# A change to a kernel

A Trainium2 kernel in raw Bass. Each change is traced through the code before it is run; then its result is given, and at the end why.

## The inputs

From the reference program:

~~~python
D_MODEL = 1024
BATCH = 1
SEQ = 512
DEPTH = 1
GROUP_HEADS = 4
HEAD_DIM = 64
GROUP_WIDTH = GROUP_HEADS * HEAD_DIM
N_GROUPS = 4
D_MIX = N_GROUPS * GROUP_WIDTH
IN_SIZES = (GROUP_WIDTH, GROUP_WIDTH, GROUP_WIDTH, GROUP_WIDTH, GROUP_HEADS, GROUP_HEADS, GROUP_WIDTH, GROUP_WIDTH, GROUP_WIDTH, GROUP_WIDTH, GROUP_WIDTH, GROUP_WIDTH, GROUP_WIDTH, GROUP_WIDTH, GROUP_WIDTH, GROUP_WIDTH)
N_IN = sum(IN_SIZES)
MLSTM_F_OFFSET = 4 * GROUP_WIDTH + GROUP_HEADS
MLSTM_CHUNK = 64
HGRN_CHUNK = 64
SCONV_WIDTH = 3
MOBA_BLOCK = 256
MOBA_TOPK = 3
MOBA_QCHUNK = 32
REL_BUCKETS = 32
REL_MAX_DIST = 128
N_MEM = 256
CROSS_HEADS = 4
CROSS_HEAD_DIM = 128
CROSS_WIDTH = CROSS_HEADS * CROSS_HEAD_DIM
D_FF = 2816
FFN_CONV_WIDTH = 3
RMS_EPS = 1e-6
NEG_BIG = -1e30
DEPTH_2 = 2
A_Q_HEADS = 8
A_KV_HEADS = 2
A_GROUP = A_Q_HEADS // A_KV_HEADS
A_WINDOW = 128
A_BLOCK = 128
B_HEADS = 8
GRID_W = 64
NA_KH = 8
NA_KW = 16
RET_HEADS = 8
RET_DK = D_MODEL // RET_HEADS
RET_CHUNK = 128
def setup_inputs(seed=0):
    out = dict(first_inputs(seed))
    for name, value in second_inputs(seed + 1).items():
        if name != "x":
            out[name + "_2"] = value
    return out
def setup_inputs(seed=0):
    import zlib
    import numpy as np
    out = dict(_drawn_inputs(seed))
    spreads = {}
    factors = {'mlstm_norm': 3.037,
     'hgrn_norm': 2.92,
     'ffn_conv_b': 8.0,
     'attn_norm_e_2': 8.0,
     'q_norm_a_2': 8.0,
     'k_norm_a_2': 8.0,
     'sink_a_2': 6.083,
     'q_norm_b_2': 8.0,
     'k_norm_b_2': 8.0,
     'rpb_b_2': 8.0,
     'ret_norm_o_2': 4.645,
     'ret_gn_o_2': 8.0,
     'mlp_norm_2': 3.254}
    for name, (base, spread) in spreads.items():
        noise = np.random.default_rng([zlib.crc32(name.encode()), seed]).standard_normal(out[name].shape)
        drawn = base * np.exp(spread * noise) if base else spread * noise
        out[name] = jnp.asarray(drawn.astype(out[name].dtype))
    for name, factor in factors.items():
        out[name] = (out[name] * factor).astype(out[name].dtype)
    return out
~~~

## The kernel

This version passes the check below. Parts that the changes do not touch are left out, as marked.

~~~python
from contextlib import ExitStack
import numpy as np
import concourse.bass as bass
from concourse import mybir
F32 = mybir.dt.float32
F32R = mybir.dt.float32r
U32 = mybir.dt.uint32
ALU = mybir.AluOpType
ACT = mybir.ActivationFunctionType
AX_X = mybir.AxisListType.X
AX_XY = mybir.AxisListType.XY
P = 128
D = 1024
KT = D // P
N = 512
T = N // P
M = 256
HD = 64
G = 256
# ... lines 20 to 26 left out
U_CO = KT // 2
FF1_PARTS = (8, 8, 6)
# ... lines 29 to 53 left out
FIRST = {}
_n = 0
for _name, _count in ORDER:
    FIRST[_name] = _n
# ... lines 58 to 62 left out
FIRST_BLOCKS = (22, 23, 24, 25, 20, 21, 26, 27)
# ... lines 64 to 80 left out
CCOL = {}
# ... lines 82 to 84 left out
    CCOL[_name] = _c
# ... lines 86 to 123 left out
def build(nc, x_in, mem_in, w_in, par_in, con_in, moba_in, alibi_in, na_in, dist_in, out):
    with ExitStack() as ctx:
        def sb(name, shape, dt=F32):
            return ctx.enter_context(nc.sbuf_tensor(name, shape, dt))
        def sem(name):
            return ctx.enter_context(nc.semaphore(name))
        gemm_ps = ctx.enter_context(nc.psum_tensor("gemm_ps", [P, 2, N], F32))
        score_ps = ctx.enter_context(nc.psum_tensor("score_ps", [P, 2, N], F32))
        turn_ps = ctx.enter_context(nc.psum_tensor("turn_ps", [P, 2, N], F32))
        out_ps = ctx.enter_context(nc.psum_tensor("out_ps", [P, 2, N], F32))
        x = sb("x", [P, KT, N])
        xh = sb("xh", [P, KT, N], F32R)
        xl = sb("xl", [P, KT, N], F32R)
# ... lines 137 to 144 left out
        sq = sb("sq", [P, 2, N])
        rstd = sb("rstd", [P, N])
        tmp = sb("tmp", [P, 2, N])
        ARENA = 43 * N
        arena_at = nc.sbuf_base
# ... lines 150 to 156 stand in the diff
            a = (arena if dt is F32 else arena_r)[:, first * N:(first + blocks) * N]
            return a.rearrange("p (b n) -> p b n", n=N)
        def c_(name, w, p0=0, p1=P):
            return con[p0:p1, CCOL[name]:CCOL[name] + w]
        ident = c_("ident", P)
        ones = c_("ones", P)
        def p_(name, i, p0=0, p1=P):
            return par[p0:p1, PCOL[name] + i:PCOL[name] + i + 1]
        proj1 = region(0, W_IN_P)
        M_Q, M_K, M_V, M_O, C_B, C_C, C_H, A_Q, A_K, A_V, H_Q, H_F, H_I, H_G = range(0, W_IN_P, 2)
        MIXER_SPLITS = {8: (H_G, 6), 9: (M_O, 0), 10: (C_H, 2)}
# ... lines 168 to 206 left out
        mh, ml = y_r[:, :].rearrange("p (b n) -> p b n", n=N), region(32, 8, F32R)
        hidden = [(region(16 * s, 8, F32R), region(16 * s + 8, 8, F32R)) for s in range(2)]
# ... lines 209 to 211 left out
        def ret_unit(h):
            half = 0 if h in ODD_HEADS[0] else 1
            return FIRST[f"odd_in{half}"] + U_HEAD * (h - ODD_HEADS[half][0])
# ... lines 215 to 219 left out
        def pair_items(kind):
            items = []
            for b in range(2 if kind == "moba" else 4):
                for t in range(T):
# ... lines 224 to 227 left out
                    if kind == "moba":
                        it.update(q=proj1[:, A_Q + b, qs], k=proj1[:, A_K + b, ks], to=4 + b,
                                  bias=[moba_bias[:, 2 * b + s, (3 - t) * P:4 * P] for s in range(2)],
                                  v=[[values_moba[:, c, r] for c in range(lo, hi)] for r in heads])
                    elif kind == "window":
                        it.update(q=proj2[:, E_AQ + b, qs], k=proj2[:, E_AK, ks], to=b,
                                  bias=[alibi[:, 2 * b + s, (lo - t + 1) * P:(hi - t + 1) * P] for s in range(2)],
                                  sink=par[:, PCOL["sink"] + 2 * b:PCOL["sink"] + 2 * b + 2],
                                  v=[[values_a[:, c, s * HD:(s + 1) * HD] for c in range(lo, hi)] for s in range(2)])
                    else:
                        it.update(q=proj2[:, E_BQ + b, qs], k=proj2[:, E_BK + b, ks], to=4 + b, turned=True,
                                  bias=[na_bias[t][:, 2 * b + s, :] for s in range(2)],
# ... lines 240 to 252 left out
        mem_raw = arena[:, 28 * N:32 * N].rearrange("p (b m) -> p b m", m=M)
        mem_h = arena_r[:, 36 * N:40 * N].rearrange("p (b m) -> p b m", m=M)
        mem_l = arena_r[:, 0:4 * N].rearrange("p (b m) -> p b m", m=M)
# ... lines 256 to 261 stand in the diff
        x_in_sem = [sem(f"x_in_{b}") for b in range(KT)]
        moba_table_in = sem("moba_table_in")
        memory_in = sem("memory_in")
# ... lines 265 to 269 left out
        unit_done = sem("unit_done")
        emptied = sem("emptied")
# ... lines 272 to 278 left out
        rhs_ready = sem("rhs_ready")
        square_ready = sem("square_ready")
        square_made = sem("square_made")
# ... lines 282 to 287 stand in the diff
        turned_v = sem("turned_v")
        bias_added = sem("bias_added")
        copied_v = sem("copied_v")
# ... lines 291 to 333 left out
        def counter(eng):
            taken = {}
            def take(s, by=1):
                taken[s] = taken.get(s, 0) + by
                eng.wait_ge(s, taken[s])
            return take, taken
        @block.sync
        def _(sp):
# ... lines 342 to 344 left out
            sp.dma_start(con[:, 0:2 * P], con_in[:, 0:2 * P]).then_inc(inputs_in, 16)
# ... lines 346 to 350 left out
            sp.dma_start(con[:, 2 * P:], con_in[:, 2 * P:]).then_inc(constants_in, 16)
            with sp.Fori(1, UNITS // RING) as i:
                for k in range(RING):
                    sp.wait_ge(unit_done, RING * i + (k + 1 - RING))
                    sp.dma_start(raw[:, k, :], w_in[bass.ds((RING * i + k) * P, P), :]).then_inc(unit_in[k], 16)
            for n in range(UNITS // RING * RING, UNITS):
                sp.wait_ge(unit_done, n + 1 - RING)
# ... lines 358 to 372 left out
        def _(pe):
            take, taken = counter(pe)
            meetings, blocks_split = [0], [0]
            def meet():
                meetings[0] += 1
# ... lines 378 to 384 stand in the diff
                        pe.wait_ge(rhs_ready, fresh + kt + 1)
                    w = slice(kt * P, (kt + 1) * P)
                    pe.matmul(o, wh[:, n % RING, w], h[:, kt, 0:width], start=(kt == 0), stop=False)
                    pe.matmul(o, wh[:, n % RING, w], l[:, kt, 0:width], start=False, stop=False)
# ... lines 389 to 394 stand in the diff
            def unit(n, h, l, nkt=KT, width=N):
                pe.wait_ge(unit_split, n + 1)
                if n >= 2:
                    pe.wait_ge(emptied, n - 1)
                products(n, nkt, h, l, width)
            def begun(n, first, end, h, l):
                pe.wait_ge(unit_split, n + 1)
                pe.wait_ge(emptied, n - 1)
                o = gemm_ps[:, n % 2, :]
                for kt in range(first, end):
                    pe.wait_ge(rhs_ready, blocks_split[0] + kt + 1)
                    w = slice(kt * P, (kt + 1) * P)
# ... lines 407 to 418 stand in the diff
                while first < min(2, n0 + count):
                    unit(first, h, l, nkt, width)
                    first += 1
                rounds = (n0 + count - first) // RING
                if rounds:
                    with pe.Fori(0, rounds) as i:
                        for n in range(first, first + RING):
                            pe.wait_ge(unit_split, RING * i + (n + 1))
                            pe.wait_ge(emptied, RING * i + (n - 1))
                            products(n, nkt, h, l, width)
                for n in range(first + RING * rounds, n0 + count):
                    unit(n, h, l, nkt, width)
            def column_sum(b, width=N, bank=0):
# ... lines 432 to 440 stand in the diff
                take(square_made, KT)
                pe.matmul(turn_ps[:, 0, :], ones, sq[:, (KT - 1) % 2, :], start=False,
                          stop=True).then_inc(square_used, 2)
            def head_norm(nb):
                for b in range(nb):
                    take(square_ready)
                    w = CCOL["stat"] + NSTAT - 2 * b
                    pe.matmul(turn_ps[:, 0, :], con[:, w:w + P], sq[:, b % 2, :], start=(b == 0),
                              stop=(b == nb - 1)).then_inc(square_used, 1)
# ... lines 450 to 474 left out
            def crossed(i, first, end):
# ... lines 476 to 483 left out
            def cross_attention(items):
                groups0 = taken.get(group_used, 0)
                cq, co = FIRST["cross_q"], FIRST["co"]
                def scores(i, it):
                    if i >= 2:
                        take(exp_ready)
                    if it["first"]:
                        pe.wait_ge(emptied, cq + it["group"] + 1)
# ... lines 492 to 510 left out
                for i in range(n + 3):
# ... lines 512 to 519 left out
                    if i == n:
                        pe.wait_ge(unit_split, co + 1)
                        pe.wait_ge(emptied, co - 1)
# ... lines 523 to 534 left out
                crossed(1, 3, 4).then_inc(unit_done, 1)
# ... lines 536 to 623 left out
            def spread_one(b, rows):
                w = CCOL["pair"] + b * P
                pe.matmul(gemm_ps[:, b % 2, :], con[:, w:w + P], rows, start=True, stop=True).then_inc(spread_ready, 1)
            def mixer_stat(b):
                take(square_ready)
                w = CCOL["stat"] + NSTAT - 2 * b
                pe.matmul(gemm_ps[:, 1, :], con[:, w:w + P], y[:, 6 + b % 2, :], start=(b == 0),
                          stop=(b == 3)).then_inc(square_used, 1)
            def finish_mixers(i):
                if i == 1:
                    pe.wait_ge(emptied, later_unit(BESIDE[0]) + 1)
# ... lines 635 to 644 left out
                if i in BESIDE:
                    n = later_unit(BESIDE[i])
                    pe.wait_ge(unit_split, n + 1)
                    pe.wait_ge(emptied, n)
                    products(n, KT, xh, xl, N, bank=0)
                if i == 6:
                    pe.wait_ge(emptied, later_unit(19) + 1)
# ... lines 652 to 657 left out
            def hgrn():
# ... lines 659 to 667 left out
                def far(s):
                    q1, q2, q3 = level_kq[1][1], edge[:, 0, :], edge[:, 1, :]
                    r = slice(s * HD, (s + 1) * HD)
                    for j, i, q in ((0, 1, q1), (1, 2, q1), (2, 3, q1), (0, 2, q2), (1, 3, q2), (0, 3, q3)):
                        bank, col = (0, i * P) if j == 0 else (1, (i if j == 1 else 0) * P)
# ... lines 673 to 707 left out
            def retention(h, s):
# ... lines 709 to 722 left out
                if s == 0:
                    pe.wait_ge(emptied, ret_unit(h) + 4)
# ... lines 725 to 745 left out
                elif s == 4:
                    take(square_added)
                    pe.matmul(turn_ps[:, 0, :], ones, sq[:, 0, :], start=True, stop=True).then_inc(square_used, 1)
# ... lines 749 to 758 left out
            def memory_sum(b):
                take(square_ready)
                pe.matmul(turn_ps[:, 1, 0:M], ones, mem_sq[:, b % 2, :], start=(b == 0),
                          stop=(b == KT - 1)).then_inc(square_used, 1)
            mix = FIRST["mix"]
            for u in range(KT):
                pe.wait_ge(unit_split, mix + u + 1)
                pe.wait_ge(emptied, mix + u - 1)
                if u == 0:
                    o = gemm_ps[:, mix % 2, :]
                    order = (6, 7, 0, 1, 2, 3, 4, 5)
                    for k, kt in enumerate(order):
                        if kt < 4 or kt > 5:
                            pe.wait_ge(rhs_ready, blocks_split[0] + k + 1)
                        else:
                            pe.wait_ge(group_used, kt - 3)
                        w = slice(kt * P, (kt + 1) * P)
                        pe.matmul(o, wh[:, mix % RING, w], xh[:, kt, :], start=(k == 0), stop=False)
                        pe.matmul(o, wh[:, mix % RING, w], xl[:, kt, :], start=False, stop=False)
                        m = pe.matmul(o, wl[:, mix % RING, w], xh[:, kt, :], start=False, stop=(k == KT - 1))
                    m.then_inc(unit_done, 1)
                    blocks_split[0] += 6
                else:
                    products(mix + u, KT, xh, xl, N)
# ... lines 783 to 789 stand in the diff
                    column_sum(u - 2)
            units(FIRST["cross_q"], 1, xh, xl, fresh=True, summing=True, summed=KT - 2)
            pe.wait_ge(emptied, FIRST["memory"] + 8)
            turn_memory_values()
            unit(FIRST["cross_q"] + 1, xh, xl)
            take(copied_v, 2)
            cross_attention(cross_items())
            for n in range(FIRST["co"] + 1, FIRST["co"] + U_CO):
                pe.wait_ge(unit_split, n + 1)
                pe.wait_ge(emptied, n - 1)
                for i, o in enumerate((score_ps[:, n % 2, :], gemm_ps[:, n % 2, :])):
                    for kt in range(4):
                        w = slice((4 * i + kt) * P, (4 * i + kt + 1) * P)
# ... lines 803 to 816 stand in the diff
            head_norm(5)
            even = FIRST["even_in"]
            def neighbour_stat(b):
                take(square_ready)
                w = CCOL["stat"] + NSTAT - 2 * b
                pe.matmul(gemm_ps[:, 1, :], con[:, w:w + P], y[:, 7 + b % 2, :], start=(b == 0),
                          stop=(b == 7)).then_inc(square_used, 1)
# ... lines 824 to 833 left out
            def prepare_neighbour(i):
                if 3 <= i <= 10:
                    neighbour_stat(i - 3)
                if 1 <= i <= 12:
                    n = even + 5 + i
                    pe.wait_ge(unit_split, n + 1)
                    pe.wait_ge(emptied, n)
                    products(n, KT, xh, xl, N, bank=0)
                if i == 13:
                    take(rows_ready)
                    pe.wait_ge(emptied, even + U_EVEN_IN)
# ... lines 845 to 857 left out
            def window_part(i):
                if i in (4, 7, 10, 13):
                    k = (i - 4) // 3
                    begun(out + k // 2, 2 * (k % 2), 2 * (k % 2) + 2, xh, xl)
            pair_attention(pair_items("neighbour"), window_part)
            blocks_split[0] += 4
            meet()
# ... lines 865 to 881 stand in the diff
                        retention(h - 1, u)
                if h == RH // 2:
                    units(FIRST["odd_out0"], KT, ret_h, ret_l, fresh=True)
            out1 = FIRST["odd_out1"]
            for s in range(U_HEAD):
                retention(RH - 1, s)
                for n, at, first, end in ((out1, 0, 0, 6), (out1 + 1, 3, 0, 2), (out1 + 1, 4, 2, 6)):
                    if s == at:
                        begun(n, first, end, ret_h, ret_l)
            for n in (out1, out1 + 1):
# ... lines 892 to 901 stand in the diff
            units(FIRST["ndown3"], KT, *hidden[1], fresh=True)
            meet()
        @block.scalar
        def _(act):
            take, taken = counter(act)
# ... lines 907 to 917 left out
            def raise_to(n):
                while raised[0] <= min(n, UNITS - 1):
                    k = raised[0]
                    act.wait_ge(unit_in[k % RING], 16 * (k // RING + 1))
                    if k >= RING:
                        act.wait_ge(unit_done, k + 1 - RING)
                    act.activation(wh[:, k % RING, :], raw[:, k % RING, :], ACT.Copy).then_inc(high_split, 1)
                    raised[0] += 1
            def squares(src, nb, width=N):
                for b in range(nb):
                    if b >= 2:
# ... lines 929 to 943 stand in the diff
                    act.activation(h[:, b, 0:width], src[:, b, 0:width], ACT.Copy,
                                   scale=p_(gain, b)).then_inc(high_made, 1)
                if b >= 2:
                    if base is None:
# ... lines 948 to 963 stand in the diff
                    take(block_ready)
                    if b < count:
                        raise_to(n0 + b)
                return ready
            def head_norm(src):
                squares(src, len(src))
                act.activation(roots, turn_ps[:, 0, :], ACT.Sqrt, bias=eps[:, 0:1],
                               scale=1.0 / HD).then_inc(std_ready, 1)
# ... lines 972 to 977 left out
            def cross_attention(items):
                items0 = taken.get(item_done, 0)
                def exps(i, it):
                    take(logits_ready)
                    for s in range(2):
                        a = 8 * (i % 3) + s
                        m = act.activation(y[:, i % 3, s * M:(s + 1) * M], score_ps[:, i % 2, s * M:(s + 1) * M], ACT.Exp,
                                           bias=small[:, a:a + 1], accum_out=small[:, a + 2:a + 3])
                    m.then_inc(exp_ready, 1)
                def copies(i, it):
# ... lines 988 to 990 left out
                    act.activation(y[:, 3 + i % 2, :], turn_ps[:, i % 2, :], ACT.Identity).then_inc(probs_copied, 1)
# ... lines 992 to 1006 left out
            def pair_attention(items, whole=False, between=lambda i: None, wide=False):
                items0 = taken.get(item_done, 0)
                def exps(i, it):
                    take(logits_ready)
                    a = 12 * (i % 3)
                    for s in range(2):
                        if it["sink"] is not None:
                            act.activation(small[:, a + 4 + s:a + 5 + s], it["sink"][:, s:s + 1], ACT.Exp,
                                           bias=small[:, a + s:a + s + 1], scale=-1.0)
# ... lines 1016 to 1047 left out
            def add_bias(n, b):
                key = b in KEY_BLOCKS
                raise_to(n + 3)
                act.wait_ge(emptied, n + 1)
                act.activation(proj1[:, b, :], proj1[:, b, :], ACT.Identity, bias=p_("b_in", b),
                               scale=HD ** -0.5 if key else 1.0).then_inc(bias_added, 1)
# ... lines 1054 to 1057 left out
            def gate_logarithms():
# ... lines 1059 to 1062 left out
                act.activation(gate_b[f, :], gate_a[f, :], ACT.Ln, bias=1.0).then_inc(gate_logs, 1)
            def copy_attended(b):
                take(turned_v)
                act.activation(values_moba[:, :, b * P:(b + 1) * P],
                               turn_ps[:, 0, :].rearrange("p (t c) -> p t c", c=P), ACT.Identity).then_inc(copied_v, 1)
            def mlstm():
# ... lines 1069 to 1084 left out
                act.activation(gate_g[0:4, :], turn_ps[0:4, 1, :], ACT.Abs).then_inc(gate_fun, 1)
# ... lines 1086 to 1090 left out
            def finish_mixers(i):
# ... lines 1092 to 1097 left out
                if i == 4:
                    take(square_used, 2)
                    act.activation(y[:, 8, :], gemm_ps[:, 1, :], ACT.Sqrt, bias=eps[:, 0:1],
                                   scale=1.0 / HD).then_inc(std_ready, 1)
                if i in BESIDE:
                    add_bias(later_unit(BESIDE[i]), LATER_BLOCKS[BESIDE[i]])
                if i in MIXER_SPLITS:
                    first, to = MIXER_SPLITS[i]
                    for b in range(2):
                        take(mixer_ready)
                        act.activation(xh[:, to + b, :], proj1[:, first + b, :], ACT.Copy).then_inc(mixer_high, 1)
            def hgrn():
                first = [(FIRST["in"] + 1 + i, b) for i, b in enumerate(FIRST_BLOCKS)]
# ... lines 1111 to 1124 left out
                act.wait_ge(bias_added, len(first))
# ... lines 1126 to 1131 left out
                act.activation(small[:, 32:48], score_ps[:, 0, 0:16], ACT.Identity).then_inc(cols_ready, 1)
                def edges(b):
                    g = log_decay[:, b, :]
                    for j in range(T):
                        t = slice(j * P, (j + 1) * P)
                        act.activation(edge[:, 0, t], g[:, t], ACT.Exp, bias=g[:, (j + 1) * P - 1:(j + 1) * P],
                                       scale=-1.0)
# ... lines 1139 to 1174 left out
            def high(j):
                take(tile_weighted)
                act.activation(ret_w[0][:, j, :], tmp[:, j % 2, :], ACT.Copy).then_inc(weights_high, 1)
            def retention(h, s):
# ... lines 1179 to 1189 left out
                elif s == 3:
# ... lines 1191 to 1194 left out
                    for c in range(2):
                        act.activation(sq[:, c, :], out_ps[:, c, :], ACT.Square).then_inc(square_made, 1)
                elif s == 4:
                    take(square_used)
                    take(square_added)
                    act.activation(rstd_r[:, :], turn_ps[:, 0, :], ACT.Sqrt, bias=eps[:, 1:2],
                                   scale=1.0 / G).then_inc(ret_std, 1)
                    if h + 1 < RH:
                        make_decay()
            def mlp(name, p):
                for b in range(FF2_PARTS[p]):
                    n = FIRST[f"{name}up{p}"] + b
                    raise_to(n + 3)
                    act.wait_ge(emptied, n + 1)
                    step(act.activation(sq[:, b % 2, :], tmp[:, b % 2, :], ACT.Square))
                    act.activation(hidden[p % 2][0][:, b, :], sq[:, b % 2, :], ACT.Copy).then_inc(hidden_raw, 1)
# ... lines 1211 to 1213 left out
            def table_piece(to, src):
                act.dma_start(to, src).then_inc(layer_tables_in, 16)
            def gated():
                b = 0
                for p in range(len(FF1_PARTS)):
                    for i in range(FF1_PARTS[p]):
# ... lines 1220 to 1223 left out
                        act.activation(sq[:, b % 2, :], tmp[:, b % 2, :], ACT.Silu,
                                       bias=p_("ffn_conv_b", b)).then_inc(hidden_raw, 1)
                        b += 1
                    if p:
                        raise_past(f"fdown{p - 1}")
            act.wait_ge(inputs_in, 32)
            meet()
            def loaded(b):
# ... lines 1232 to 1238 stand in the diff
            step(act.activation(gates[0:HD, :], gates[0:HD, :], ACT.Identity, bias=p_("b_gates", 0, 0, HD)))
            gate_logarithms()
            hgrn()
            mlstm()
            pair_attention(pair_items("moba"), between=finish_mixers, wide=True)
            def memory_block(b):
                act.activation(mem_h[:, b, :], mem_raw[:, b, :], ACT.Copy,
                               scale=p_("mem_norm", b)).then_inc(high_made, 1)
# ... lines 1247 to 1253 stand in the diff
                    memory_block(2 * b + 1)
                if b == 4:
# ... lines 1256 to 1262 stand in the diff
                take(turned_v)
                act.activation(cross_v[:, :, b * M:(b + 1) * M].rearrange("p t (b c) -> p t b c", c=P),
                               out_ps[:, b, :].rearrange("p (b t c) -> p t b c", t=2, c=P),
                               ACT.Identity).then_inc(copied_v, 1)
            raise_to(FIRST["cross_q"] + 4)
# ... lines 1268 to 1275 stand in the diff
            stored_tail = stored(FIRST["fdown2"])
            def stored_and_loaded(b):
                stored_tail(b)
                if b < 6:
                    table_piece(arena[:, (23 + b) * N:(24 + b) * N], alibi_in[:, b * N:(b + 1) * N])
            def split_and_loaded(b):
# ... lines 1282 to 1288 stand in the diff
            take(proj_raw)
            head_norm([proj2[:, E_AQ + b, :] for b in range(5)])
            even = FIRST["even_in"]
            def prepare_neighbour(i):
                if 1 <= i <= 12:
                    raise_to(even + 8 + i)
                if 2 <= i <= 9:
                    b = i - 2
                    act.wait_ge(emptied, even + 6 + b + 1)
# ... lines 1298 to 1300 left out
                if i == 11:
                    take(square_used, 2)
                    act.activation(y[:, 8, :], gemm_ps[:, 1, :], ACT.Sqrt, bias=eps[:, 0:1],
                                   scale=1.0 / HD).then_inc(std_ready, 1)
                if 17 <= i <= 18:
                    copy_values([values_b[:, :, k * P:(k + 1) * P] for k in (2 * (i - 17), 2 * (i - 17) + 1)], gemm_ps)
# ... lines 1307 to 1319 stand in the diff
            act.activation(small[:, 32:48], small[:, 16:32], ACT.Ln, bias=1.0).then_inc(gate_fun, 1)
            make_decay()
            for h in range(RH):
                for u in range(U_HEAD):
                    raise_to(ret_unit(h) + u + 3)
                    if u == 4:
                        act.wait_ge(emptied, ret_unit(h) + 2)
                        act.activation(ret_qk[0], head_in[h % 2][:, 0:2, :], ACT.Copy).then_inc(keys_high, 1)
                    if u >= 4:
                        act.wait_ge(emptied, ret_unit(h) + u + 1)
                        a = head_in[h % 2][:, u, :]
                        act.activation(a, a, ACT.Silu).then_inc(proj_ready, 1)
                    if h:
                        retention(h - 1, u)
                if h == RH // 2:
# ... lines 1335 to 1341 stand in the diff
                raise_past(f"ndown{p - 1}")
            ready = stored(FIRST["ndown3"])
            for b in range(KT):
                ready(b)
# ... lines 1346 to 1349 left out
        def _(dve):
            take, taken = counter(dve)
# ... lines 1352 to 1357 left out
            def done(ins, s=dve_step):
                ins.then_inc(s, 1)
                take(s)
            def stt(o, a, scalar, b, op0, op1, s=dve_step):
                done(dve.scalar_tensor_tensor(out=o, in0=a, scalar=scalar, in1=b, op0=op0, op1=op1), s)
# ... lines 1363 to 1365 left out
            def low(src, gain, h, l, b, s=rhs_ready, width=N):
                take(high_made)
                stt(l[:, b, 0:width], src[:, b, 0:width], p_(gain, b), h[:, b, 0:width].bitcast(F32), ALU.mult,
                    ALU.subtract, s)
            def inverse(a=None):
# ... lines 1371 to 1378 stand in the diff
            def scaled(n, dst, s=None, rows=P, width=N, rs=None, factor=1.0, src=None, bank=None):
                dve.wait_ge(unit_done, n + 1)
                a = gemm_ps[0:rows, n % 2 if bank is None else bank, 0:width]
                r = (rstd if rs is None else rs)[0:rows, 0:width]
                if src is not None:
                    a, r = src(a), src(r)
# ... lines 1385 to 1394 left out
            def fill(count=1):
                for _ in range(count):
                    scaled(later_unit(filled[0]), proj1[:, LATER_BLOCKS[filled[0]], :])
                    filled[0] += 1
            def mixer_out(b):
                out, gain, gate = ((mixed, "hgrn_norm", H_G), (mixed_m, "mlstm_norm", M_O))[b // 2]
                i = b % 2
# ... lines 1402 to 1412 stand in the diff
                    store_one(n0, b, first)
                    if squared:
                        add_square(b)
            def store_one(n0, b, first):
                dve.wait_ge(unit_done, n0 + b + 1)
                ps = gemm_ps[:, (n0 + b) % 2, :]
                if first:
                    done(dve.tensor_copy(y[:, b, :], ps), emptied)
                else:
                    done(dve.tensor_tensor(y[:, b, :], y[:, b, :], ps, ALU.add), emptied)
            def add(n0, gain=None, h=None, l=None):
                for b in range(KT):
                    dve.wait_ge(unit_done, n0 + b + 1)
# ... lines 1426 to 1432 stand in the diff
                    s = 8 * (i % 3)
                    if i >= 3:
                        take(probs_turned)
                    done(dve.tensor_reduce(small[:, s:s + 2], score_ps[:, i % 2, :].rearrange("p (s m) -> p s m", m=M),
# ... lines 1437 to 1562 left out
            def hgrn():
                lb = par[:, PCOL["hgrn_lb"]:PCOL["hgrn_lb"] + 2]
                a, e, r = small[:, 16:18], small[:, 18:20], small[:, 20:22]
                first = [(FIRST["in"] + 1 + i, proj1[:, b, :]) for i, b in enumerate(FIRST_BLOCKS)]
# ... lines 1567 to 1701 left out
            def mlp(name, p):
# ... lines 1703 to 1707 left out
                for b in range(FF2_PARTS[p]):
                    n = FIRST[f"{name}up{p}"] + b
                    dve.wait_ge(unit_done, n + 1)
# ... lines 1711 to 1714 left out
            def gated():
# ... lines 1716 to 1718 left out
                for p in range(len(FF1_PARTS)):
                    for i in range(FF1_PARTS[p]):
# ... lines 1721 to 1724 left out
                        dve.wait_ge(unit_done, n + 2)
# ... lines 1726 to 1754 left out
            def finish_mixers(i):
# ... lines 1756 to 1777 left out
                if i == 8:
                    dve.memset(eps[:, 2:3], 0.0).then_inc(mixer_ready, 1)
# ... lines 1780 to 1782 left out
            def memory_scaled(u):
                o = cross_k if u < 4 else cross_vf
                scaled(FIRST["memory"] + u, o[:, u % 4, :], width=M, rs=mem_rstd)
            for b in range(KT):
                if b < 4:
                    for m in (2 * b, 2 * b + 1):
                        low(mem_raw, "mem_norm", mem_h, mem_l, m, dve_step, M)
                if b == 5:
# ... lines 1791 to 1802 stand in the diff
                scaled(FIRST["cross_q"] + b, cross_q[:, b, :], factor=P ** -0.5)
# ... lines 1804 to 1821 stand in the diff
            inverse()
            for b in range(6):
                scaled(FIRST["even_in"] + b, proj2[:, b, :])
            done(dve.memset(eps[:, 2:3], 0.0), proj_raw)
# ... lines 1826 to 1831 left out
            def prepare_neighbour(i):
                if 1 <= i <= 12:
                    b = 5 + i
                    scaled(FIRST["even_in"] + b, proj2[:, b, :].rearrange("p (c r) -> p r c", r=8), bank=0,
                           src=lambda a: a.rearrange("p (r c) -> p r c", r=8))
# ... lines 1837 to 1884 left out
def _blocks(w, nkt=KT, start=0):
# ... lines 1886 to 1888 left out
def _stream(inp):
    units = []
# ... lines 1891 to 1950 left out
    for name, src in (("qa", "q_norm_a_2"), ("ka", "k_norm_a_2"), ("qb", "q_norm_b_2"), ("kb", "k_norm_b_2")):
# ... lines 1952 to 1966 left out
def _na_bias(rpb):
    q = np.arange(P)
    out = []
    for t, lo, hi in ((0, 0, 2), (1, 0, 3), (3, 2, 4)):
# ... lines 1971 to 1974 left out
        col = np.clip(kc[None] - qc[:, None] + 15, 0, 30)
# ... lines 1976 to 2002 left out
~~~

## The check

Each version is built for the chip and then run in the instruction-level simulator with its race detector on. The run must end, and the outputs must be finite and agree with the reference within bounds. A version can fail by a data race, a semaphore race, a deadlock, NaN or inf, wrong values, a read of memory that it has not written, or a refusal by the build. The simulator fills memory that was never written with NaN and refuses most reads of bytes that still belong to an earlier tile.

## Change 1, to the kernel above

~~~diff
--- before.py
+++ after.py
@@ -150,7 +150,7 @@
         arena = sb("arena", [P, ARENA])
         con = sb("con", [P, CONSTS])
         small = sb("small", [P, 64])
-        eps = sb("eps", [P, 4])
+        eps = sb("eps", [P, 12])
         par = sb("par", [P, PARAMS])
         arena_r = nc.alloc_sbuf_tensor_at("arena_r", [P, ARENA], F32R, offset=arena_at)
         def region(first, blocks, dt=F32):
@@ -256,6 +256,8 @@
         mem_rstd = arena[:, 40 * N:40 * N + M]
         mem_sq = tmp[:, 1, :].rearrange("p (s m) -> p s m", m=M)
         square_sum = tmp[:, 0, :]
+        token_std, token_rstd = eps[:, 4:8], eps[:, 8:12]
+        spread_rstd = turn_ps[:, 1, :]
         roots = y[:, 4, :]
         inputs_in = sem("inputs_in")
         constants_in = sem("constants_in")
@@ -282,6 +284,9 @@
         square_added = sem("square_added")
         square_used = sem("square_used")
         std_ready = sem("std_ready")
+        token_rstd_ready = sem("token_rstd_ready")
+        rstd_spread = sem("rstd_spread")
+        half_crossed = sem("half_crossed")
         rows_ready = sem("rows_ready")
         spread_ready = sem("spread_ready")
         spread_used = sem("spread_used")
@@ -378,7 +383,7 @@
                 pe.drain().then_inc(at_pe, 1)
                 pe.wait_ge(at_act, meetings[0])
                 pe.wait_ge(at_dve, meetings[0])
-            def products(n, nkt, h, l, width, fresh=None, summing=False, start=0, summed=0, bank=None):
+            def products(n, nkt, h, l, width, fresh=None, summing=False, start=0, summed=0, bank=None, after=None):
                 o = gemm_ps[:, n % 2 if bank is None else bank, 0:width]
                 for kt in range(start, nkt):
                     if fresh is not None:
@@ -389,6 +394,8 @@
                     last = pe.matmul(o, wl[:, n % RING, w], h[:, kt, 0:width], start=False, stop=(kt == nkt - 1))
                     if summing and summed <= kt < KT - 1:
                         column_sum(kt)
+                    if after is not None and kt == nkt - 3:
+                        after()
                 last.then_inc(unit_done, 1)
                 if summing:
                     column_sum(KT - 1)
@@ -407,12 +414,12 @@
                     pe.matmul(o, wh[:, n % RING, w], h[:, kt, :], start=(kt == 0), stop=False)
                     pe.matmul(o, wh[:, n % RING, w], l[:, kt, :], start=False, stop=False)
                     pe.matmul(o, wl[:, n % RING, w], h[:, kt, :], start=False, stop=False)
-            def units(n0, count, h, l, nkt=KT, width=N, fresh=False, summing=False, summed=0):
+            def units(n0, count, h, l, nkt=KT, width=N, fresh=False, summing=False, summed=0, after=None):
                 if fresh:
                     pe.wait_ge(unit_split, n0 + 1)
                     if n0 >= 2:
                         pe.wait_ge(emptied, n0 - 1)
-                    products(n0, nkt, h, l, width, blocks_split[0], summing, summed=summed)
+                    products(n0, nkt, h, l, width, blocks_split[0], summing, summed=summed, after=after)
                     blocks_split[0] += nkt
                     n0, count = n0 + 1, count - 1
                 first = n0
@@ -432,9 +439,25 @@
                 take(square_ready)
                 pe.matmul(turn_ps[:, bank, 0:width], ones, sq[:, b % 2, 0:width], start=(b == 0),
                           stop=(b == KT - 1)).then_inc(square_used, 1)
-            def units_summed(n0, h, l, nkt=KT, fresh=False):
-                units(n0, KT, h, l, nkt, fresh=fresh)
-                added_sum()
+            def whole_sum():
+                take(square_added, KT - 1)
+                pe.matmul(turn_ps[:, 0, :], ones, square_sum, start=True, stop=True).then_inc(square_used, 2)
+            def token_sums(squares, first):
+                for c in range(T):
+                    col = CCOL["col"] + 4 - c
+                    m = pe.matmul(turn_ps[:, 0, 0:T], squares[:, c * P:(c + 1) * P], con[:, col:col + T],
+                                  start=(first and c == 0), stop=(not first and c == T - 1), skip_group_check=True)
+                return m
+            def token_norm():
+                take(square_added, KT - 2)
+                token_sums(square_sum, True)
+                take(square_made, KT)
+                token_sums(sq[:, (KT - 1) % 2, :], False).then_inc(square_used, 2)
+                take(token_rstd_ready)
+                for c in range(T):
+                    m = pe.matmul(spread_rstd[:, c * P:(c + 1) * P], token_rstd[:, c:c + 1].broadcast_to([P, P]),
+                                  ident, start=True, stop=True)
+                m.then_inc(rstd_spread, 1)
             def added_sum():
                 take(square_added, KT - 2)
                 pe.matmul(turn_ps[:, 0, :], ones, square_sum, start=True, stop=False)
@@ -783,7 +806,7 @@
                 if u < 4:
                     memory_sum(2 * u)
                     memory_sum(2 * u + 1)
-            added_sum()
+            token_norm()
             for u in range(8):
                 unit(FIRST["memory"] + u, mem_h, mem_l, width=M)
                 if u >= 2:
@@ -803,14 +826,17 @@
                         pe.matmul(o, wh[:, n % RING, w], cross_h[:, kt, :], start=(kt == 0), stop=False)
                         pe.matmul(o, wh[:, n % RING, w], cross_l[:, kt, :], start=False, stop=False)
                         last = pe.matmul(o, wl[:, n % RING, w], cross_h[:, kt, :], start=False, stop=(kt == 3))
+                    if i == 0 and n == FIRST["co"] + U_CO - 1:
+                        last.then_inc(half_crossed, 1)
                 last.then_inc(unit_done, 1)
-            added_sum()
+            token_norm()
             units(FIRST["fup0"], 1, xh, xl, fresh=True, summing=True)
             units(FIRST["fup0"] + 1, 2 * FF1_PARTS[0] - 1, xh, xl)
             for p in (1, 2):
                 units(FIRST[f"fup{p}"], 2 * FF1_PARTS[p], xh, xl)
                 units(FIRST[f"fdown{p - 1}"], KT, *hidden[(p - 1) % 2], nkt=FF1_PARTS[p - 1], fresh=True)
-            units_summed(FIRST["fdown2"], *hidden[0], nkt=FF1_PARTS[2], fresh=True)
+            units(FIRST["fdown2"], KT, *hidden[0], nkt=FF1_PARTS[2], fresh=True)
+            token_norm()
             units(FIRST["even_in"], 6, xh, xl, fresh=True, summing=True)
             pe.wait_ge(emptied, FIRST["even_in"] + 6)
             turn_values([proj2[:, E_AV, :]])
@@ -865,17 +891,16 @@
             for n in (out, out + 1):
                 products(n, KT, xh, xl, N, start=4)
             units(out + 2, KT - 2, xh, xl)
-            added_sum()
-            units(FIRST["mup0"], 1, mh, ml, fresh=True)
+            units(FIRST["mup0"], 1, mh, ml, fresh=True, after=whole_sum)
             units(FIRST["mup0"] + 1, 7, mh, ml)
             for p in (1, 2, 3):
                 units(FIRST[f"mup{p}"], 8, mh, ml)
                 units(FIRST[f"mdown{p - 1}"], KT, *hidden[(p - 1) % 2], fresh=True)
-            units_summed(FIRST["mdown3"], *hidden[1], fresh=True)
+            units(FIRST["mdown3"], KT, *hidden[1], fresh=True)
             for h in range(RH):
                 for u in range(U_HEAD):
                     if h == 0 and u == 0:
-                        units(ret_unit(0), 1, xh, xl, fresh=True)
+                        units(ret_unit(0), 1, xh, xl, fresh=True, after=whole_sum)
                     else:
                         unit(ret_unit(h) + u, xh, xl)
                     if h:
@@ -892,10 +917,9 @@
                 products(n, KT, ret_h, ret_l, N, blocks_split[0], start=KT - 2)
             blocks_split[0] += KT
             units(out1 + 2, KT - 2, ret_h, ret_l)
-            added_sum()
             take(ret_std)
             take(head_done)
-            units(FIRST["nup0"], 8, xh, xl, fresh=True)
+            units(FIRST["nup0"], 8, xh, xl, fresh=True, after=whole_sum)
             for p in (1, 2, 3):
                 units(FIRST[f"nup{p}"], 8, xh, xl)
                 units(FIRST[f"ndown{p - 1}"], KT, *hidden[(p - 1) % 2], fresh=True)
@@ -929,15 +953,20 @@
                         take(square_used)
                     act.activation(sq[:, b % 2, 0:width], src[b], ACT.Square).then_inc(square_ready, 1)
                 take(square_used, min(2, nb))
-            def prepare(src, gain, h, ready=None, added=False):
+            def prepare(src, gain, h, ready=None, adds=0, tokens=False, banks={}):
                 base = taken.get(square_added, 0)
                 act.activation(eps[:, 3:4], eps[:, 0:1], ACT.Sqrt)
                 for b in range(KT):
-                    high_and_square(src, gain, h, b, ready, base=base if added else None)
-                if added:
-                    taken[square_added] = base + KT - 2
-                finish_norm(rstd[:, :])
-            def high_and_square(src, gain, h, b, ready=None, width=N, base=None):
+                    high_and_square(src, gain, h, b, ready, base=base if adds else None, bank=banks.get(b))
+                if adds:
+                    taken[square_added] = base + adds
+                if tokens:
+                    take(square_used, 2)
+                    act.activation(token_std, turn_ps[:, 0, 0:T], ACT.Sqrt, bias=eps[:, 0:1],
+                                   scale=1.0 / D).then_inc(std_ready, 1)
+                else:
+                    finish_norm(rstd[:, :])
+            def high_and_square(src, gain, h, b, ready=None, width=N, base=None, bank=None):
                 if ready is not None:
                     ready(b)
                 if h is not None:
@@ -948,16 +977,19 @@
                         take(square_used)
                     else:
                         act.wait_ge(square_added, base + max(1, b - 2))
-                act.activation(sq[:, b % 2, 0:width], src[:, b, 0:width],
+                act.activation(sq[:, b % 2, 0:width], src[:, b, 0:width] if bank is None else bank,
                                ACT.Square).then_inc(square_ready if base is None else square_made, 1)
             def finish_norm(dst, width=N, bank=0):
                 take(square_used, 2)
                 act.activation(dst, turn_ps[:, bank, 0:width], ACT.Sqrt, bias=eps[:, 0:1],
                                scale=1.0 / D).then_inc(std_ready, 1)
-            def stored(n0):
+            def stored(n0, direct=False):
                 def ready(b):
                     raise_to(n0 + b + 3)
-                    act.wait_ge(emptied, n0 + b + 1)
+                    if direct and b == KT - 1:
+                        act.wait_ge(unit_done, n0 + b + 1)
+                    else:
+                        act.wait_ge(emptied, n0 + b + 1)
                 return ready
             def added_to(n0, count):
                 def ready(b):
@@ -1232,7 +1264,7 @@
                 act.wait_ge(x_in_sem[b], 16)
                 if b in (1, 4, 6):
                     raise_to((1, 4, 6).index(b))
-            prepare(x, "norm_mix_pre", xh, loaded, added=True)
+            prepare(x, "norm_mix_pre", xh, loaded, adds=KT - 2)
             raise_to(3)
             act.wait_ge(emptied, FIRST["in"] + 1)
             raise_to(4)
@@ -1247,7 +1279,7 @@
                 if b >= 2:
                     take(square_used)
                 act.activation(mem_sq[:, b % 2, :], mem_raw[:, b, :], ACT.Square).then_inc(square_ready, 1)
-            mixed_out = stored(FIRST["mix"])
+            mixed_out = stored(FIRST["mix"], direct=True)
             def mixed_and_memory(b):
                 if b < 4:
                     memory_block(2 * b)
@@ -1256,7 +1288,8 @@
                     finish_norm(mem_rstd, M, 1)
                 mixed_out(b)
             act.wait_ge(memory_in, 16)
-            prepare(y, None, None, mixed_and_memory, added=True)
+            prepare(y, None, None, mixed_and_memory, adds=KT - 2, tokens=True,
+                    banks={KT - 1: gemm_ps[:, (FIRST["mix"] + KT - 1) % 2, :]})
             prepare(x, "norm_cross_pre", xh, added_to(FIRST["memory"] + 3, 8))
             raise_to(FIRST["cross_q"] + 3)
             for b in range(2):
@@ -1268,8 +1301,15 @@
             cross_attention(cross_items())
             def crossed(b):
                 raise_to(FIRST["co"] + b // 2 + 3)
-                act.wait_ge(emptied, FIRST["co"] + b // 2 + 1)
-            prepare(y, None, None, crossed, added=True)
+                if b < KT - 2:
+                    act.wait_ge(emptied, FIRST["co"] + b // 2 + 1)
+                elif b == KT - 2:
+                    act.wait_ge(half_crossed, 1)
+                else:
+                    act.wait_ge(unit_done, FIRST["co"] + U_CO)
+            last = (FIRST["co"] + U_CO - 1) % 2
+            prepare(y, None, None, crossed, adds=KT - 2, tokens=True,
+                    banks={KT - 2: score_ps[:, last, :], KT - 1: gemm_ps[:, last, :]})
             prepare(x, "norm_ffn_pre", xh, lambda b: take(block_ready))
             gated()
             act.wait_ge(emptied, FIRST["fdown1"] + KT)
@@ -1282,7 +1322,7 @@
                 take(block_ready)
                 if b < 6:
                     table_piece(na_all[:, b * N:(b + 1) * N], na_in[:, b * N:(b + 1) * N])
-            prepare(y, None, None, stored_and_loaded, added=True)
+            prepare(y, None, None, stored_and_loaded, adds=KT - 2, tokens=True)
             prepare(x, "attn_norm_e_2", xh, split_and_loaded)
             raise_to(FIRST["even_in"] + 8)
             copy_values([values_a])
@@ -1307,13 +1347,13 @@
             pair_attention(pair_items("window"), whole=True, between=prepare_neighbour)
             pair_attention(pair_items("neighbour"))
             meet()
-            prepare(x, "mlp0", mh, stored(FIRST["even_out"]), added=True)
+            prepare(x, "mlp0", mh, stored(FIRST["even_out"]), adds=KT - 1)
             mlp("m", 0)
             for p in (1, 2, 3):
                 mlp("m", p)
                 raise_past(f"mdown{p - 1}")
             act.wait_ge(emptied, FIRST["mdown2"] + KT)
-            prepare(x, "ret_norm_o_2", xh, stored(FIRST["mdown3"]), added=True)
+            prepare(x, "ret_norm_o_2", xh, stored(FIRST["mdown3"]), adds=KT - 1)
             act.dma_start(dist, dist_in).then_inc(distances_in, 16)
             step(act.activation(small[:, 16:32], par[:, PCOL["dec_f"]:PCOL["dec_f"] + 16], ACT.Abs))
             step(act.activation(small[:, 16:32], small[:, 16:32], ACT.Exp, scale=-1.0))
@@ -1335,7 +1375,7 @@
                     raise_past("odd_out0")
             for s in range(U_HEAD):
                 retention(RH - 1, s)
-            prepare(x, "mlp1", xh, stored(FIRST["odd_out1"]), added=True)
+            prepare(x, "mlp1", xh, stored(FIRST["odd_out1"]), adds=KT - 1)
             mlp("n", 0)
             for p in (1, 2, 3):
                 mlp("n", p)
@@ -1371,8 +1411,12 @@
                 a = rstd[:, :] if a is None else a
                 take(std_ready)
                 done(dve.reciprocal(a, a))
+            def inverse_tokens():
+                take(std_ready)
+                done(dve.reciprocal(token_rstd, token_std), token_rstd_ready)
+                take(rstd_spread)
             def add_normed(post, pre, b):
-                stt(tmp[:, b % 2, :], y[:, b, :], p_(post, b), rstd[:, :], ALU.mult, ALU.mult)
+                stt(tmp[:, b % 2, :], y[:, b, :], p_(post, b), spread_rstd, ALU.mult, ALU.mult)
                 done(dve.tensor_tensor(x[:, b, :], x[:, b, :], tmp[:, b % 2, :], ALU.add), block_ready)
                 if b:
                     low(x, pre, xh, xl, b - 1)
@@ -1402,11 +1446,11 @@
                 take(spread_ready)
                 stt(out[:, i, :], out[:, i, :], p_(gain, i), gemm_ps[:, b % 2, :], ALU.mult, ALU.mult, spread_used)
                 done(dve.tensor_tensor(proj1[:, gate + i, :], out[:, i, :], proj1[:, gate + i, :], ALU.mult), mixer_ready)
-            def add_square(b):
+            def add_square(b, end=KT - 1):
                 take(square_made)
                 if b == 1:
                     done(dve.tensor_tensor(square_sum, sq[:, 0, :], sq[:, 1, :], ALU.add), square_added)
-                elif 1 < b < KT - 1:
+                elif 1 < b < end:
                     done(dve.tensor_tensor(square_sum, square_sum, sq[:, b % 2, :], ALU.add), square_added)
             def store(n0, first, squared=False):
                 for b in range(KT):
@@ -1426,7 +1470,7 @@
                     done(dve.tensor_tensor(x[:, b, :], x[:, b, :], gemm_ps[:, (n0 + b) % 2, :], ALU.add), emptied)
                     if gain:
                         low(x, gain, h, l, b)
-                        add_square(b)
+                        add_square(b, KT)
             def cross_attention(items):
                 def logits(i, it):
                     take(scores_ready)
@@ -1791,12 +1835,10 @@
                     inverse(mem_rstd)
                 store_one(FIRST["mix"], b, True)
                 add_square(b)
-            inverse()
-            memory_scaled(0)
+            inverse_tokens()
             for b in range(KT):
-                if b < 7:
-                    memory_scaled(b + 1)
                 add_normed("norm_mix_post", "norm_cross_pre", b)
+                memory_scaled(b)
             low(x, "norm_cross_pre", xh, xl, KT - 1)
             inverse()
             for b in range(2):
@@ -1804,18 +1846,25 @@
             cross_attention(cross_items())
             for i in range(U_CO):
                 n = FIRST["co"] + i
-                dve.wait_ge(unit_done, n + 1)
+                if i == U_CO - 1:
+                    dve.wait_ge(half_crossed, 1)
+                else:
+                    dve.wait_ge(unit_done, n + 1)
                 done(dve.tensor_copy(y[:, 2 * i, :], score_ps[:, n % 2, :]))
+                if i == U_CO - 1:
+                    add_square(2 * i)
+                    dve.wait_ge(unit_done, n + 1)
                 done(dve.tensor_copy(y[:, 2 * i + 1, :], gemm_ps[:, n % 2, :]), emptied)
-                add_square(2 * i)
+                if i < U_CO - 1:
+                    add_square(2 * i)
                 add_square(2 * i + 1)
-            inverse()
+            inverse_tokens()
             for b in range(KT):
                 add_normed("norm_cross_post", "norm_ffn_pre", b)
             low(x, "norm_ffn_pre", xh, xl, KT - 1)
             inverse()
             gated()
-            inverse()
+            inverse_tokens()
             for b in range(KT):
                 add_normed("norm_ffn_post", "attn_norm_e_2", b)
             low(x, "attn_norm_e_2", xh, xl, KT - 1)
~~~

### Trace

1. The diff in order.
- `eps` grows from 4 to 12 columns; `token_std`, `token_rstd` take columns 4:8 and 8:12; `spread_rstd` names `turn_ps` bank 1.
- New semaphores: `token_rstd_ready`, `rstd_spread`, `half_crossed`.
- `products`/`units` gain `after`, called at `kt == nkt - 3`.
- `units_summed` goes; `whole_sum`, `token_sums`, `token_norm` arrive.
- PE call sites: `token_norm` after mix, co and fdown2; `whole_sum` inside mup0, ret_unit(0) and nup0; `half_crossed` on the last co unit.
- ACT: `prepare` takes `adds`, `tokens`, `banks`; `stored(direct)`; `crossed` waits earlier for blocks 6 and 7.
- DVE: `inverse_tokens`, `add_normed` reads `spread_rstd`, `add_square` has an `end`, memory scaling moves after `add_normed`, and the last co unit is split.

2. Token sum arithmetic. `token_sums` uses `squares[:, c*P:(c+1)*P]` as stationary [128,128] and four columns of `con` as moving. Output row p, column j gets the sum over features where the constant's column j is one. The window `CCOL["col"] + 4 - c` puts a one in column c if it stands at index 4; the contents of "col" are left out. Start is true only for the first call at c=0; the other seven matmuls write the same four columns and accumulate, which the Trainium skill's page on PSUM supports through the has_written bits. Eight blocks are covered: `square_sum` holds 0..6 (`1 < b < KT - 1` adds 2..6), and `sq[:, 1, :]` holds block 7.

3. Spread. The stationary `token_rstd[:, c:c+1].broadcast_to([P, P])` holds r[k] in every column, and `ident` is moving: out[m,n] = r[n]. Four slices of 128 fill one 2 KiB bank. Each start clears bits but leaves data, and no slice accumulates. `stt(..., y, ..., spread_rstd, ...)` on VectorE has only one PSUM tensor input, which is legal.

4. New bytes: who writes first? `token_std` comes from ACT with `std_ready`; DVE takes it, writes `token_rstd` with `token_rstd_ready`; PE takes that, writes bank 1 with `rstd_spread`; DVE takes that before `add_normed`. The chain closes. No printed access touches `eps` columns 4 and up otherwise.

5. Is bank 1 of `turn_ps` free? At mix, `memory_sum` used it and ACT read it in `finish_norm(mem_rstd, M, 1)`. That read precedes the token square root in ACT's program, whose `std_ready` leads to PE's spread. During `add_normed`, `column_sum` writes bank 0. The next bank 1 writes, in cross attention, come after cross_q products that wait `rhs_ready` for block 7, hence after DVE's last read. At co the cross attention copies are ordered by the same chain; at fdown2, `column_sum` uses bank 0.

6. Counts of `square_added`. With default end, b=1..6 give 6: `adds=KT - 2`, and PE takes 6 in `token_norm`. With `add_square(b, KT)`, b=1..7 give 7: `adds=KT - 1`, and `whole_sum` takes 7. PE no longer takes `square_made` for the three whole sums. Does a later PE take then go stale? All printed whole sums follow the last `token_norm`, and retention at s==4 takes `square_added`, so no printed PE take of `square_made` follows. `square_used` still rises by 2 against ACT's 2.

7. Can `after=whole_sum` lock? At mup0 it sits after kt=5. PE waits for 7 adds; DVE's block 7 needs `high_made` from ACT and `unit_done` of even_out+7, issued earlier. ACT's square 7 waits `base + 5`. None waits for mup0. `tmp[:, 0, :]` is rewritten only after the norm's `std_ready`, which follows PE's read. It writes `turn_ps` bank 0 while the open group is in `gemm_ps`.

8. Memory loop. DVE now runs `add_normed(b)`, then `memory_scaled(b)`, which waits unit memory+b. At b=0, PE runs unit memory after `token_norm`; its split was raised by `mixed_out` at most to mix+10. At b=4, the unit needs `raise_to(memory+4)`, ACT step 1, needing block 1. PE also passes `column_sum(1)`, ACT's square 1, same step. DVE's `low(3)` needs ACT step 3, whose square 2 needed `column_sum(0)`, after unit 2, which waits for scaling of memory 0. At b=7, unit 7 follows `column_sum(4)`, needing ACT step 4, with block 4 long added. No cycle appears.

9. Co split. `half_crossed` fires on the kt=3 matmul of i=0, so `score_ps` bank `last` is complete. DVE copies it, runs `add_square(6)`, then waits `unit_done`, copies `gemm_ps` and raises `emptied`. ACT's square 6 waits `base + 4` (block 4 added); square 7 waits `base + 5`. Both adds happen at i=2. ACT indexes the same bank, `(co + U_CO - 1) % 2`. No lock.

10. ACT's direct reads: does a later PE write race them? Unit memory+1 reuses bank (mix+7)%2 and waits only DVE's `emptied`. But `token_norm` stands before it and does `take(square_made, KT)`, which includes the direct square. The same closes `gemm_ps` and `score_ps` at co, before fup0.

11. Do ACT and DVE read one bank together? At mix+7 both wait the same `unit_done`; ACT squares `gemm_ps` while `store_one` copies it. Nothing orders the pair, and both occur again at co. They are two reads, so no value depends on order. The Trainium skill's PSUM page says read against read on one bank and quadrant raises a collision on silicon. Whether the simulator's detector treats two reads as a conflict is not shown. This stays open, as the one real hazard found.

12. Weighing. Values, counts and orders close; growth is 32 bytes per partition. The riskiest new access is ACT's direct read of PSUM beside DVE's copy: its write-after-read side is closed by `take(square_made, KT)` in `token_norm`, leaving only concurrent reads. The forecast is a pass, with a PSUM bank conflict as the main alternative.

Verdict before the run: it passes the check (chance of passing: 64 in 100).

### Result

The version failed with a data race.

~~~text
PsumBankConflict: PSUM bank conflict (core 0): Activation READ(gemm_ps) and the earlier DVE READ(gemm_ps) both use PSUM bank 0, partitions 0-31, and nothing orders them: the earlier instruction is DVE instruction #343 and engine Activation is only synchronized with DVE instructions through #341.
Prior Instruction I-13194 : DVE TensorCopy wait:S[unit_done]>=37 out=[dt.float32@y_all_set+3584:[[4608, 128], [1, 512]]] in=[dt.float32@gemm_ps_set:[[1024, 128], [1, 512]]]  update:S[emptied]++1
Current Instruction I-10288 : ACT Activation wait:S[square_added]>=11 out=[dt.float32@sq_set+512:[[1024, 128], [1, 512]]] in=[dt.float32@gemm_ps_set:[[1024, 128], [1, 512]], 0, 1, 0] func=ActivationFunctionType.Square  update:S[square_made]++1
~~~

## Trying a fix

Step 11 found this. `unit_done>=37` is `store_one`'s wait for mix block 7, and `square_added>=11` is 6 + 5, the direct square's wait. A repair must order the pair: let DVE take `square_made` before copying, also for both co banks.

~~~diff
--- before.py
+++ after.py
@@ -1834,6 +1834,9 @@
                 if b == 5:
                     inverse(mem_rstd)
+                if b == KT - 1:
+                    add_square(b)
                 store_one(FIRST["mix"], b, True)
-                add_square(b)
+                if b < KT - 1:
+                    add_square(b)
             inverse_tokens()
             for b in range(KT):
@@ -1851,12 +1854,14 @@
                 else:
                     dve.wait_ge(unit_done, n + 1)
+                if i == U_CO - 1:
+                    add_square(2 * i)
                 done(dve.tensor_copy(y[:, 2 * i, :], score_ps[:, n % 2, :]))
                 if i == U_CO - 1:
-                    add_square(2 * i)
+                    add_square(2 * i + 1)
                     dve.wait_ge(unit_done, n + 1)
                 done(dve.tensor_copy(y[:, 2 * i + 1, :], gemm_ps[:, n % 2, :]), emptied)
                 if i < U_CO - 1:
                     add_square(2 * i)
-                add_square(2 * i + 1)
+                    add_square(2 * i + 1)
             inverse_tokens()
             for b in range(KT):
~~~

Each copy now follows the square's completion, so ACT and DVE no longer read one bank unordered. The counts stay equal. No cycle appears: squares 6 and 7 wait for adds up to block 5 and for `half_crossed` or `unit_done`, none of which needs the delayed copies. `emptied` still follows the copy. The remaining risk is a fault later in the run, at co, fdown2 or the moved whole sums, which the first stop hid. Chance of passing: 83 in 100.

The patched version passed the check.

The run confirms that ordering ACT's squares before DVE's copies lets the whole check pass; it was not run on a chip. The patch cures the fault and keeps the direct PSUM squares. It gives up the overlap of each copy with the square of the same bank at mix block 7 and at co blocks 6 and 7. The co hunk was not tested alone, so no run proves that it was needed.

## Why change 1 failed

The deciding rule is in the Trainium skill's PSUM page: a ScalarE read beside a VectorE read on one bank and quadrant is a collision that raises an error, and the readers mostly get wrong data. On a chip the values are therefore at risk when the two reads overlap. Before the change ACT waited for `emptied` and squared `y`, so DVE's copy always came first.

The trace in hindsight. Step 11 found the place and then misjudged it. Its "They are two reads, so no value depends on order" is false: the PSUM page that it cites says that colliding readers mostly get wrong data, and it counts read against read. Whether the check's detector objects was fairly left open, and the run settled it.

A shared wait on the producer gives no edge between its two readers, so the hazard was certain to be present and deserved more weight than "only concurrent reads". Step 12's "Values, counts and orders close" was false, because the order of this pair did not close. It did name a PSUM bank conflict as the main alternative to a pass.

Step 9 checked at co that the bank was complete and that nothing locked, but not the order of the reads. Step 10's `take(square_made, KT)` does hold, but it protects only against the later PE write. The same semaphore, taken by DVE before its copy, is the edge that the patched version uses.

To carry over. When a change lets ScalarE read a PSUM bank directly that VectorE also reads, look for a semaphore edge, direct or through another engine, from one read to the other. A shared wait on the producer is not one, and read against read on one bank and quadrant counts as a conflict.
